# A change to a kernel

A Trainium2 kernel in Tile for eight cores. Each change is traced through the code before it is run; then its result is given, and at the end why.

## The inputs

From the reference program:

~~~python
D_MODEL = 1024
BATCH = 1
SEQ = 512
DEPTH = 2
D_MIX = 1024
MLA_HEADS = 8
QK_NOPE = 64
QK_ROPE = 32
QK_HEAD = QK_NOPE + QK_ROPE
V_HEAD = 64
Q_LORA = 384
KV_LORA = 256
MLA_WIDTH = MLA_HEADS * V_HEAD
ROPE_THETA = 10000.0
Q_BLOCK = 128
POOL_WINDOWS = (2, 4, 8, 16)
POOL_GROUPS = len(POOL_WINDOWS)
POOL_WIDTH = D_MIX - MLA_WIDTH
POOL_GROUP_DIM = POOL_WIDTH // POOL_GROUPS
D_IN = Q_LORA + KV_LORA + QK_ROPE + POOL_WIDTH
D_FF = 2816
EPS = 1e-6
kernel_name = "hybrid_mla_pool_macaron_encoder"
_drawn_inputs = setup_float32
def setup_float32(seed: int = 0) -> dict:
    key = jax.random.key(0)
    ks = jax.random.split(key, 20)
    f32 = jnp.float32
    def w(k, shape, fan_in):
        return jax.random.normal(k, shape, f32) * (fan_in ** -0.5)
    def gain(k, shape):
        return 1.0 + 0.02 * jax.random.normal(k, shape, f32)
    return {
        "x": jax.random.normal(ks[0], (BATCH, SEQ, D_MODEL), f32),
        "ffn1_norm": gain(ks[1], (DEPTH, D_MODEL)),
        "ffn1_w_gu": w(ks[2], (DEPTH, D_MODEL, 2 * D_FF), D_MODEL),
        "ffn1_w_down": w(ks[3], (DEPTH, D_FF, D_MODEL), D_FF),
        "mix_norm": gain(ks[4], (DEPTH, D_MODEL)),
        "w_in": w(ks[5], (DEPTH, D_MODEL, D_IN), D_MODEL),
        "q_lat_norm": gain(ks[6], (DEPTH, Q_LORA)),
        "kv_lat_norm": gain(ks[7], (DEPTH, KV_LORA)),
        "w_uq": w(ks[8], (DEPTH, Q_LORA, MLA_HEADS * QK_HEAD), Q_LORA),
        "w_uk": w(ks[9], (DEPTH, KV_LORA, MLA_HEADS * QK_NOPE), KV_LORA),
        "w_uv": w(ks[10], (DEPTH, KV_LORA, MLA_HEADS * V_HEAD), KV_LORA),
        "q_norm": gain(ks[11], (DEPTH, QK_HEAD)),
        "k_norm": gain(ks[12], (DEPTH, QK_HEAD)),
        "w_pool": w(ks[13], (DEPTH, POOL_GROUPS, POOL_GROUP_DIM, POOL_GROUP_DIM), POOL_GROUP_DIM),
        "pool_scale": gain(ks[14], (DEPTH, POOL_WIDTH)),
        "w_out": w(ks[15], (DEPTH, D_MIX, D_MODEL), D_MIX),
        "ffn2_norm": gain(ks[16], (DEPTH, D_MODEL)),
        "ffn2_w_gu": w(ks[17], (DEPTH, D_MODEL, 2 * D_FF), D_MODEL),
        "ffn2_w_down": w(ks[18], (DEPTH, D_FF, D_MODEL), D_FF),
    }
def setup_float32(seed=0):
    import zlib
    import numpy as np
    out = dict(_drawn_inputs(seed))
    spreads = {}
    factors = {'ffn1_norm': 4.879,
     'mix_norm': 3.926,
     'q_lat_norm': 8.0,
     'kv_lat_norm': 8.0,
     'q_norm': 8.0,
     'k_norm': 8.0,
     'pool_scale': 4.023,
     'ffn2_norm': 6.246}
    for name, (base, spread) in spreads.items():
        noise = np.random.default_rng([zlib.crc32(name.encode()), seed]).standard_normal(out[name].shape)
        drawn = base * np.exp(spread * noise) if base else spread * noise
        out[name] = __import__('jax').numpy.asarray(drawn.astype(out[name].dtype))
    for name, factor in factors.items():
        out[name] = (out[name] * factor).astype(out[name].dtype)
    return out
def setup_inputs():
    return {k: jnp.asarray(v).astype(jnp.bfloat16) for k, v in setup_float32(0).items()}
~~~

## The kernel

This version passes the check below. Parts that the changes do not touch are left out, as marked.

~~~python
import numpy as np
import ml_dtypes
import concourse.bass as bass
from concourse import mybir
ALL = ("core_a", "core_b", "hbm")
BF = mybir.dt.bfloat16
F32 = mybir.dt.float32
F16 = mybir.dt.float16
I32 = mybir.dt.int32
ACT = mybir.ActivationFunctionType
ALU = mybir.AluOpType
AX = mybir.AxisListType
GROUPS = [list(range(8))]
EPS = 1e-6
HID = 352
LAT = {"P": 0.2, "V": 0.13, "S": 0.2}
# ... lines 17 to 33 left out
def _band_table():
    out = np.zeros((8, 128, 5, 128), np.float32)
    for core in range(8):
        w = (2, 4, 8, 16)[core // 2]
        left, right = w // 2, w - 1 - w // 2
        full = np.zeros((512, 512), np.float32)
        for i in range(512):
            lo, hi = max(i - left, 0), min(i + right + 1, 512)
            full[lo:hi, i] = 1.0 / (hi - lo)
# ... lines 43 to 46 left out
class Ev:
    def __init__(self):
        self.t = None
class Sched:
    def __init__(self):
        self.free = {"P": 0.0, "V": 0.0, "S": 0.0}
        self.threads = []
        self.n = 0
    def spawn(self, gen, t, prio=0):
        ev = Ev()
        self.n += 1
        self._next({"gen": gen, "prio": prio, "n": self.n, "ev": ev}, t, None)
        return ev
    def _next(self, th, t, eng):
        self.now = t + LAT.get(eng, 0.0)
        try:
            th["req"] = th["gen"].send(eng)
        except StopIteration:
            th["ev"].t = self.now
            return
        if isinstance(th["req"], tuple):
            th["req"], th["sp"] = {th["req"][0]: th["req"][1]}, th["req"][2] if len(th["req"]) > 2 else 0
        else:
            th["sp"] = 0
        same = eng == "P" and isinstance(th["req"], dict) and "P" in th["req"]
        th["t"] = t if same else self.now
        self.threads.append(th)
    def run(self):
        while self.threads:
            best = None
            for th in self.threads:
                r = th["req"]
                if isinstance(r, Ev):
                    if r.t is None:
                        continue
                    key = (max(th["t"], r.t), -1, 0, th["n"])
                    eng = None
                elif isinstance(r, float):
                    key, eng = (th["t"] + r, -1, 0, th["n"]), None
                else:
                    eng = min(r, key=lambda e: max(th["t"], self.free[e]) + r[e])
                    key = (max(th["t"], self.free[eng]), th["sp"], th["prio"], th["n"])
                if best is None or key < best[0]:
                    best = (key, th, eng)
            key, th, eng = best
            self.threads.remove(th)
            if eng is None:
                self._next(th, key[0], None)
            else:
                end = key[0] + th["req"][eng]
                self.free[eng] = end
                self._next(th, end, eng)
def kernel(tc, ins, outs):
    nc = tc.nc
    v, s, pe, sp = nc.vector, nc.scalar, nc.tensor, nc.sync
    out = outs[0]
    ident_d = nc.inline_tensor(np.eye(128).astype(ml_dtypes.bfloat16), name="ident_tab")
    rope_d = nc.inline_tensor(_rope_table(), name="rope_tab")
    band_d = nc.inline_tensor(_band_table(), name="band_tab")
    sc = Sched()
    with (
        tc.sbuf_pool(name="const", bufs=1) as cp,
        tc.sbuf_pool(name="wts", bufs=1) as wp,
        tc.sbuf_pool(name="act", bufs=2) as ap,
        tc.sbuf_pool(name="st", bufs=2) as stp,
        tc.psum_pool(name="ps", bufs=1) as pp,
    ):
        def bank(tag, dtype=F32, shape=None):
# ... lines 115 to 137 stand in the diff
        wdn = [wp.tile([128, 3, 1024], BF, name=f"wdn{i}") for i in range(3)]
        for w in wgu:
            nc.gpsimd.memset(w[:, :, :, HID:384], 0.0)
        def load_gu(f):
            l, key = f // 2, ("ffn1", "ffn2")[f % 2]
            src = ins[key + "_w_gu"][l].rearrange("(c p) n -> p c n", p=128)
            for cc in range(4):
                for h in range(2):
                    sp.dma_start(
                        out=wgu[f % 3][:, cc * 2 : cc * 2 + 2, h, 0:HID],
                        in_=src[:, cc * 2 : cc * 2 + 2, bass.ds(pid * HID + h * 2816, HID)],
                    )
        def load_dn(f):
            l, key = f // 2, ("ffn1", "ffn2")[f % 2]
            dsrc = ins[key + "_w_down"][l]
            for t in range(2):
                sp.dma_start(out=wdn[f % 3][:, t, :], in_=dsrc[t * 128 : t * 128 + 128, :])
            sp.dma_start(out=wdn[f % 3][0:96, 2, :], in_=dsrc[256:352, :])
        rope = cp.tile([128, 4, 64], F32, name="rope")
        band = cp.tile([128, 5, 128], BF, name="band")
        mixw = [{}, {}]
        def load_mix(l):
            m = mixw[l]
            m["uqb"] = wp.tile([128, 3, 96], BF, name=f"wuqb{l}")
            sp.dma_start(out=m["uqb"][:], in_=ins["w_uq"][l].rearrange("(t p) n -> p t n", p=128))
            m["ukvb"] = wp.tile([128, 2, 128], BF, name=f"wukvb{l}")
            sp.dma_start(out=m["ukvb"][:, :, 0:64], in_=ins["w_uk"][l].rearrange("(t p) n -> p t n", p=128))
            sp.dma_start(out=m["ukvb"][:, :, 64:128], in_=ins["w_uv"][l].rearrange("(t p) n -> p t n", p=128))
            m["latg"] = wp.tile([128, 5], BF, name=f"latg{l}")
            sp.dma_start(out=m["latg"][:, 0:3], in_=ins["q_lat_norm"][l].rearrange("(t p) -> p t", p=128))
            sp.dma_start(out=m["latg"][:, 3:5], in_=ins["kv_lat_norm"][l].rearrange("(t p) -> p t", p=128))
            m["qkb"] = wp.tile([128, 2, 96], BF, name=f"qkgb{l}")
            sp.dma_start(out=m["qkb"][:, 0, :], in_=ins["q_norm"][l].partition_broadcast(128))
            sp.dma_start(out=m["qkb"][:, 1, :], in_=ins["k_norm"][l].partition_broadcast(128))
            m["pool"] = wp.tile([128, 64], BF, name=f"wpool{l}")
            sp.dma_start(out=m["pool"][:], in_=ins["w_pool"][l, 0])
            m["psb"] = wp.tile([128, 1], BF, name=f"psb{l}")
            sp.dma_start(out=m["psb"][64:128, :], in_=ins["pool_scale"][l].unsqueeze(1))
            m["out"] = wp.tile([128, 1024], BF, name=f"wout{l}")
            sp.dma_start(out=m["out"][0:64, :], in_=ins["w_out"][l, bass.ds(pid * 64, 64), :])
# ... lines 178 to 191 stand in the diff
        load_mix(0)
        load_gu(1)
        load_dn(1)
        load_gu(2)
        load_dn(2)
        load_mix(1)
        def prep_mix(l):
            m = mixw[l]
            E = lambda dv, ds: {"V": dv, "S": ds}
            def ev(e, dst, src, scale=None):
                if e == "S":
                    s.activation(dst, src, ACT.Copy, scale=1.0 if scale is None else scale)
                elif scale is None:
                    v.tensor_copy(dst, src)
                else:
                    v.tensor_scalar(dst, src, scale, None, ALU.mult)
            lg = wp.tile([128, 5], F32, name=f"latgf{l}")
            ev((yield E(0.07, 0.2)), lg[:], m["latg"][:])
            m["uq"] = wp.tile([128, 3, 128], F16, name=f"wuq{l}")
            m["ukv"] = wp.tile([128, 2, 128], F16, name=f"wukv{l}")
            for t in range(3):
                ev((yield E(0.15, 0.2)), m["uq"][:, t, 0:96], m["uqb"][:, t, :], lg[:, t : t + 1])
            for t in range(2):
                ev((yield E(0.15, 0.2)), m["ukv"][:, t, :], m["ukvb"][:, t, :], lg[:, 3 + t : 4 + t])
            ev((yield E(0.1, 0.2)), m["uq"][:, :, 96:112], m["uq"][:, :, 80:96])
            ev((yield E(0.1, 0.2)), m["uq"][:, :, 112:128], m["uq"][:, :, 64:80])
            m["ps"] = wp.tile([128, 1], F32, name=f"pscale{l}")
            ev((yield E(0.07, 0.2)), m["ps"][64:128, :], m["psb"][64:128, :])
            g = wp.tile([128, 2, 96], F32, name=f"qkg{l}")
            ev((yield E(0.15, 0.2)), g[:, 0, :], m["qkb"][:, 0, :], 1.0 / 16)
            ev((yield E(0.15, 0.2)), g[:, 1, :], m["qkb"][:, 1, :], float(np.sqrt(96.0)))
            tab = wp.tile([128, 4, 256], F32, name=f"qktab{l}")
            for i, o_pe, o_n in ((0, 64, 0), (1, 128, 192)):
                bc = lambda a, b: g[:, i, a:b].unsqueeze(1).to_broadcast([128, 4, b - a])
                yield ("V", 0.35)
                v.tensor_copy(tab[:, :, o_n : o_n + 64], bc(0, 64))
                yield ("V", 0.25)
                v.tensor_tensor(tab[:, :, o_pe : o_pe + 32], rope[:, :, 0:32], bc(64, 96), ALU.mult)
                yield ("V", 0.15)
                v.tensor_tensor(tab[:, :, o_pe + 32 : o_pe + 48], rope[:, :, 32:48], bc(80, 96), ALU.mult)
                yield ("V", 0.15)
                v.tensor_tensor(tab[:, :, o_pe + 48 : o_pe + 64], rope[:, :, 48:64], bc(64, 80), ALU.mult)
            m["tab"] = tab
        def rsqrt(val, n, o):
            y = stp.tile([128, n], I32, tag=f"rs0_{n}", bufs=4, name="rs0")
            yield ("V", 0.08)
            v.tensor_scalar(y[:], val.bitcast(I32), -0.5, float(0x5F1FFFF9), ALU.mult, ALU.add)
            y = y[:].bitcast(F32)
            for it, (k0, k1) in enumerate(((-0.703952253, 0.703952253 * 2.38924456), (-0.5, 1.5))):
                a = stp.tile([128, n], F32, tag=f"rsa_{n}", bufs=4, name="rsa")
                b = stp.tile([128, n], F32, tag=f"rsb_{n}", bufs=4, name="rsb")
                y1 = stp.tile([128, n], F32, tag=f"rsy_{n}_{it}", bufs=4, name="rsy")
                yield ("V", 0.08)
                v.tensor_tensor(a[:], y, y, ALU.mult)
                yield ("V", 0.08)
                v.scalar_tensor_tensor(b[:], a[:], k0, val, ALU.mult, ALU.mult)
                yield ("V", 0.08)
                v.scalar_tensor_tensor(y1[:], b[:], k1, y, ALU.add, ALU.mult)
                y = y1[:]
            o[0] = y
        def broadcast(dst, src, stream, **pat):
            with tc.collective(replica_groups=GROUPS, shared_outs=[dst], sems=1, stream=stream) as cc:
                (sem,) = cc.sems
                inc = cc.remote_dma_broadcast_einops(dst, src, remote_sem=sem, **pat)
                cc.wait_inc(sem, inc, acquire=[dst])
        def copy(e, dst, src, **kw):
            if e == "S":
                s.activation(dst, src, ACT.Copy, **kw)
            else:
                v.tensor_copy(dst, src)
        xT, xa = {}, {}
        def norm_gather(j, kind, l):
            x = xT[j]
            sq = ap.tile([128, 8, 16], BF, tag=f"sq{j}", bufs=1, name="sq")
            yield ("S", 0.2)
            s.activation(sq[:], x[:], ACT.Square)
            xg = ap.tile([128, 8, 16], F32, tag=f"xg{j}", bufs=1, name="xg")
            g = gains[:, kind, l, :].unsqueeze(2).to_broadcast([128, 8, 16])
            def gained():
                yield gready
                yield ("V", 0.2)
                v.tensor_tensor(xg[:], x[:], g, ALU.mult)
            sc.spawn(gained(), sc.now - 0.15, -1)
            ps = bank(f"a{j}", F32, [128, 16])
            yield ("P", 0.25, -2)
            for c in range(8):
                pe.matmul(ps[:], lhsT=ones[:], rhs=sq[:, c, :], start=(c == 0), stop=(c == 7))
            val = stp.tile([128, 16], F32, tag="val", bufs=4, name="val")
            yield ("V", 0.08)
            v.tensor_scalar(val[:], ps[:], 1.0 / 1024, EPS, ALU.mult, ALU.add)
            o = [None]
            yield from rsqrt(val[:], 16, o)
            xn = ap.tile([128, 8, 16], F16, tag=f"xn{j}", bufs=2, name="xn")
            yield ("V", 0.2)
# ... lines 286 to 294 stand in the diff
                e = yield (eng or {"S": 0.48, "V": 0.6})
                src = ps[:].rearrange("p c (S r) -> p S c r", r=16)
                copy(e, part[:, :, hf * 4 : hf * 4 + 4, :], src)
            for hf in range(2):
                ps = bank(("a", "b")[hf] + str(j), F32, [128, 4, 128])
                yield ("P", dur * 4, pr)
                for c in range(4):
                    mm(ps[:, c, :], hf * 4 + c)
                evs.append(sc.spawn(evac(ps, hf, None), sc.now))
            yield evs[0]
            yield evs[1]
# ... lines 306 to 324 stand in the diff
            w, x = wgu[f % 3], xa[j]
            gp, up = bank(f"a{j}", F32, [128, 3, 128]), bank(f"b{j}", F32, [128, 3, 128])
            th = ap.tile([128, 3, 128], F32, tag="th", bufs=3, name="th")
            sg = ap.tile([128, 3, 128], F32, tag="sg", bufs=3, name="sg")
            h = ap.tile([128, 3, 128], F16, tag=f"h{j}", bufs=1, name="h")
            def silu(t0, t1):
                n = t1 - t0
                yield ("S", 0.05 + 0.105 * n)
                s.activation(th[:, t0:t1], gp[:, t0:t1], ACT.Tanh, scale=0.5)
                yield ("V", 0.06 + 0.135 * n)
                v.scalar_tensor_tensor(sg[:, t0:t1], th[:, t0:t1], 1.0, gp[:, t0:t1], ALU.add, ALU.mult)
                yield ("V", 0.06 + 0.135 * n)
                v.scalar_tensor_tensor(h[:, t0:t1], sg[:, t0:t1], 1.0 / 32, up[:, t0:t1], ALU.mult, ALU.mult)
            evs = []
            for t in range(3):
                for hh, ps in ((0, gp), (1, up)):
                    yield ("P", 0.53, pr)
                    for c in range(8):
# ... lines 343 to 349 stand in the diff
                if t == 1:
                    evs.append(sc.spawn(silu(0, 2), sc.now))
                if t == 2:
                    evs.append(sc.spawn(silu(2, 3), sc.now))
            yield evs[0]
            yield evs[1]
            if j == 1 and f % 2 == 0:
                pgo[f // 2].t = sc.now
            def mm(ps, c):
                for t in range(3):
                    k = 128 if t < 2 else 96
                    pe.matmul(
                        ps,
                        lhsT=wdn[f % 3][0:k, t, c * 128 : c * 128 + 128],
                        rhs=h[0:k, t, :],
# ... lines 365 to 371 stand in the diff
            d = {"front": [Ev() for _ in range(4)], "prow_ev": [Ev() for _ in range(4)]}
            d["prow"] = wp.tile([128, 4, 128], F16, name=f"prow{l}")
            d["qT"] = wp.tile([128, 4, 128], F16, name=f"qT{l}")
            d["kT"] = wp.tile([128, 4, 128], F16, name=f"kT{l}")
            d["vb"] = wp.tile([128, 4, 66], F16, name=f"vb{l}")
            d["qk"] = wp.tile([128, 4, 2, 97], F16, name=f"qk{l}")
            nc.gpsimd.memset(d["kT"][96:97, :, :], -1.0)
            nc.gpsimd.memset(d["vb"][:, :, 64:65], 1.0)
# ... lines 380 to 433 stand in the diff
            tq = ap.tile([128, 256], F32, tag="tq", bufs=4, name="tq")
            def sumsq(col, lo, hi):
                junk = ap.tile([128, 96], BF, tag="junk", bufs=4, name="junk")
                yield ("S", 0.25)
                s.activation(junk[:, 0 : hi - lo], ph[:, lo:hi], ACT.Square, accum_out=ss[:, col : col + 1])
            def gainrope():
                yield ("V", 0.34)
                v.tensor_tensor(tq[:], ph[:, 0:256], m["tab"][:, j, :], ALU.mult)
                pv = tq[:, 64:192].rearrange("p (a b) -> p a b", a=2)
                yield ("V", 0.1)
                v.tensor_tensor(pv[:, :, 0:32], pv[:, :, 0:32], pv[:, :, 32:64], ALU.add)
            t0 = sc.now
            eq = [sc.spawn(sumsq(*a), t0) for a in ((1, 128, 160), (2, 192, 256), (0, 0, 96))]
            val = stp.tile([128, 3], F32, tag="val3", bufs=4, name="val3")
            tt = stp.tile([128, 4], F32, tag="tt", bufs=4, name="tt")
            yield ("V", 0.08)
            v.tensor_tensor(tt[:, 0:2], ph[:, 320:322], epsc[:], ALU.add)
            yield ("V", 0.08)
            v.tensor_copy(val[:, 1:2], tt[:, 1:2])
            eg = sc.spawn(gainrope(), sc.now)
            ep = sc.spawn(prow(), sc.now)
            for e in eq:
                yield e
            yield ("V", 0.08)
            v.scalar_tensor_tensor(tt[:, 2:3], ss[:, 1:2], tt[:, 1:2], ss[:, 2:3], ALU.mult, ALU.add)
            yield ("V", 0.08)
            v.scalar_tensor_tensor(val[:, 0:1], tt[:, 0:1], EPS, ss[:, 0:1], ALU.mult, ALU.add)
            yield ("V", 0.08)
            v.scalar_tensor_tensor(val[:, 2:3], tt[:, 1:2], 96.0 * EPS, tt[:, 2:3], ALU.mult, ALU.add)
            o = [None]
            yield from rsqrt(val[:], 3, o)
            r = o[0]
            qk = d["qk"]
            yield eg
            def kscale():
                yield ("V", 0.08)
                v.scalar_tensor_tensor(tt[:, 3:4], r[:, 2:3], tt[:, 1:2], r[:, 1:2], ALU.mult, ALU.mult)
                yield ("V", 0.08)
                v.tensor_scalar(qk[:, j, 1, 64:96], tq[:, 128:160], tt[:, 3:4], None, ALU.mult)
            ek = sc.spawn(kscale(), sc.now)
            def vscale():
                yield ("S", 0.2)
                s.activation(d["vb"][:, j, 0:64], ph[:, 256:320], ACT.Copy, scale=r[:, 1:2])
            def qscale():
                yield ("V", 0.1)
                v.tensor_scalar(qk[:, j, 0, 0:96], tq[:, 0:96], r[:, 0:1], None, ALU.mult)
            eqs = sc.spawn(qscale(), sc.now)
            yield ("S", 0.2)
            s.activation(qk[:, j, 1, 0:64], tq[:, 192:256], ACT.Copy, scale=r[:, 2:3])
            evv = sc.spawn(vscale(), sc.now)
# ... lines 484 to 486 left out
            pt = bank(f"b{j}", F16, [96, 2, 128])
            yield ("P", 0.14, 1)
            pe.transpose(pt[:, 1, :], qk[:, j, 1, 0:96], id16[:])
            pe.transpose(pt[:, 0, :], qk[:, j, 0, 0:96], id16[:])
            yield ("S", 0.16)
            s.activation(d["kT"][0:96, j, :], pt[:, 1, :], ACT.Copy)
            yield ("V", 0.12)
            v.tensor_copy(d["qT"][0:96, j, :], pt[:, 0, :])
            yield evv
        def attend(l, j):
            m, d = mixw[l], mx[l]
            qk, qT, kT, vb, prow = d["qk"], d["qT"], d["kT"], d["vb"], d["prow"]
            ay = ap.tile([128, 128], F16, tag=f"ay{j}", bufs=1, name="ay")
            def pool():
                pm = bank(f"b{j}", F32, [128, 128])
                terms = [(j, 0 if j == 0 else (2 if j == 3 else 1))]
                if j < 3:
                    terms.append((j + 1, 3))
                if j > 0:
                    terms.append((j - 1, 4))
                yield ("P", 0.2, 3)
                for n, (jj, b) in enumerate(terms):
                    pe.matmul(pm[:], lhsT=prow[:, jj, :], rhs=band[:, b, :], start=(n == 0), stop=(n == len(terms) - 1))
                mxd = ap.tile([128, 128], F16, tag="mxd", bufs=4, name="mxd")
                yield ("S", 0.16)
                s.activation(mxd[:], pm[:], ACT.Copy)
                py = bank(f"b{j}", F32, [128, 128])
                yield ("P", 0.07, 3)
                pe.matmul(py[64:128, :], lhsT=m["pool"][:], rhs=mxd[:], start=True, stop=True)
                yield ("S", 0.25)
                s.activation(ay[64:128, :], py[64:128, :], ACT.Copy, scale=m["ps"][64:128, :])
            pd = sc.spawn(pool(), sc.now, 3)
            ps = bank(f"a{j}", F32, [128, 512])
            yield ("P", 0.27, 2)
            pe.matmul(ps[:], lhsT=qT[0:96, j, :], rhs=kT[0:96, :, :], start=True, stop=True)
            yield ("V", 0.6)
            v.tensor_reduce(qk[:, j, 0, 96:97], ps[:], AX.X, ALU.max)
            pt = bank(f"a{j}", F16, [97, 128])
            yield ("P", 0.07, 1)
            pe.transpose(pt[:], qk[:, j, 0, :], id16[:])
            yield ("V", 0.1)
            v.tensor_copy(qT[96:97, j, :], pt[96:97, :])
            yield pd
            st = bank(f"b{j}", F32, [128, 4, 128])
            yield ("P", 0.27, 1)
            for t in range(4):
                pe.matmul(st[:, t, :], lhsT=kT[0:97, t, :], rhs=qT[0:97, j, :], start=True, stop=True)
            pT = ap.tile([128, 4, 128], F16, tag=f"pT{j}", bufs=1, name="pT")
            yield ("S", 0.48)
            s.activation(pT[:], st[:], ACT.Exp, scale=16.0)
            po = bank(f"a{j}", F32, [128, 65])
            yield ("P", 0.15, 1)
            for t in range(4):
                pe.matmul(po[:], lhsT=pT[:, t, :], rhs=vb[:, t, 0:65], start=(t == 0), stop=(t == 3))
            rc = stp.tile([128, 1], F32, tag="rc", bufs=4, name="rc")
            yield ("V", 0.07)
            v.reciprocal(rc[:], po[:, 64:65])
            av = ap.tile([128, 64], F16, tag="av", bufs=4, name="av")
            yield ("V", 0.12)
            v.tensor_scalar(av[:], po[:, 0:64], rc[:], None, ALU.mult)
            pa = bank(f"a{j}", F16, [64, 128])
            yield ("P", 0.07, 1)
            pe.transpose(pa[:], av[:], id16[:])
            yield ("V", 0.12)
            v.tensor_copy(ay[0:64, :], pa[:])
            def mm(dst, c):
                pe.matmul(dst, lhsT=m["out"][:, c * 128 : c * 128 + 128], rhs=ay[:], start=True, stop=True)
            yield from evac_reduce(j, mm, 0.07, id16, 4)
        gready = Ev()
# ... lines 556 to 561 stand in the diff
            v.memset(epsc[:, 1:2], EPS)
            gps = bank("b0", BF, [128, 48])
            yield ("P", 0.1)
            pe.transpose(gps[:], gsrc[:], ident[0:48, 0:48])
# ... lines 566 to 590 stand in the diff
                yield from front(l, j)
                mx[l]["front"][j].t = sc.now
# ... lines 593 to 599 stand in the diff
            yield ("P", 0.1)
            pe.transpose(pt[:], xo[:].rearrange("p r c -> p (r c)"), ident[:])
            xr = ap.tile([128, 128], BF, tag=f"xr{j}", bufs=1, name="xr")
            yield ("V", 0.12)
            v.tensor_copy(xr[:], pt[:])
            fin = ap.tile([128, 8, 128], BF, tag=f"fin{j}", bufs=1, name="fin")
            broadcast(fin[:], xr[:], f"ag{j}", repeat="R p f -> S p R f")
            sp.dma_start(
                out=out[0, j * 128 : j * 128 + 128, :].rearrange("(R r) (c d) -> (r c) R d", r=16, c=8),
                in_=fin[:],
            )
        def reload():
            for e in mx[0]["front"]:
                yield e
# ... lines 614 to 619 stand in the diff
        ET = mybir.EngineType
# ... lines 621 to 627 stand in the diff
~~~

## The check

Each version is built for the chip and then run in the instruction-level simulator with its race detector on. The run must end, and the outputs must be finite and agree with the reference within bounds. A version can fail by a data race, a semaphore race, a deadlock, NaN or inf, wrong values, a read of memory that it has not written, or a refusal by the build. The simulator fills memory that was never written with NaN and refuses most reads of bytes that still belong to an earlier tile. Tile gives a tile its slot at its first write; tiles of one tag take their slots in the order in which the code first writes them, while other ready work may be reordered; a deadlock over slots is found when the kernel is built.

## Change 1, to the kernel above

~~~diff
--- before.py
+++ after.py
@@ -115,23 +115,21 @@
             return pp.tile(shape or [128, 512], dtype, tag=tag, bufs=1, name="bk" + tag)
         ident = cp.tile([128, 128], BF, name="ident")
         s.dma_start(out=ident[:], in_=ident_d[:, :])
-        pid = nc.sync.partition_id()
-        x0 = cp.tile([128, 4, 128], BF, name="x0")
-        for j in range(4):
-            sp.dma_start(
-                out=x0[:, j, :],
-                in_=ins["x"][0, bass.ds(pid * 16 + 128 * j, 16), :].rearrange("r (c d) -> (r c) d", c=8),
-            )
+        xrow = [cp.tile([128, 1024], BF, name=f"xrow{j}") for j in range(4)]
+        sp.dma_start(out=xrow[0][:], in_=ins["x"][0, 0:128, :])
         gsrc = cp.tile([48, 128], BF, name="gsrc")
         for n, key in enumerate(("ffn1_norm", "mix_norm", "ffn2_norm")):
             s.dma_start(
                 out=gsrc[n * 16 : n * 16 + 16, :], in_=ins[key][:, :].rearrange("l (c d) -> (l c) d", c=8)
             )
+        pid = nc.sync.partition_id()
+        x0 = cp.tile([128, 4, 128], BF, name="x0")
         id16 = cp.tile([128, 128], F16, name="id16")
         id8 = cp.tile([128, 128], F16, name="id8")
-        sel = cp.tile([128, 64], F16, name="sel")
+        sel = cp.tile([128, 2, 64], F16, name="sel")
         ones = cp.tile([128, 128], BF, name="ones")
         lones = cp.tile([128, 2], BF, name="lones")
+        warm = cp.tile([128, 128], BF, name="warm")
         epsc = cp.tile([128, 2], F32, name="epsc")
         gains = cp.tile([128, 3, 2, 8], F32, name="gains")
         wgu = [wp.tile([128, 8, 2, 384], BF, name=f"wgu{i}") for i in range(3)]
@@ -178,14 +176,28 @@
             sp.dma_start(out=m["out"][64:128, :], in_=ins["w_out"][l, bass.ds(pid * 64 + 512, 64), :])
         wlat = wp.tile([128, 8, 768], BF, name="wlat")
         wrow = wp.tile([128, 8, 128], BF, name="wrow")
+        wls = wp.tile([128, 8, 128], BF, name="wls")
+        nc.gpsimd.memset(wls[:, :, 80:96], 0.0)
         def load_in(l):
             wic = ins["w_in"][l].rearrange("(c p) n -> p c n", p=128)
+            wlt = ins["w_in"][l][:, 0:640].rearrange("(c p) (t n) -> p c t n", p=128, n=128)
+            for t in range(5):
+                sp.dma_start(out=wls[:, :, t * 16 : t * 16 + 16], in_=wlt[:, :, t, bass.ds(pid * 16, 16)])
+            sp.dma_start(out=wls[:, :, 96:128], in_=wic[:, :, 640:672])
             for cc in range(4):
                 sp.dma_start(out=wlat[:, cc * 2 : cc * 2 + 2, :], in_=wic[:, cc * 2 : cc * 2 + 2, 0:768])
             sp.dma_start(out=wrow[:], in_=wic[:, :, bass.ds((pid // 2) * 128 + 672, 128)])
-            mixw[l]["lat"], mixw[l]["row"] = wlat, wrow
+            mixw[l].update(lat=wlat, row=wrow, ls=wls)
         load_gu(0)
+        sp.dma_start(out=xrow[1][:], in_=ins["x"][0, 128:256, :])
         load_dn(0)
+        for j in range(2, 4):
+            sp.dma_start(out=xrow[j][:], in_=ins["x"][0, j * 128 : j * 128 + 128, :])
+        for j in range(4):
+            sp.dma_start(
+                out=x0[:, j, :],
+                in_=ins["x"][0, bass.ds(pid * 16 + 128 * j, 16), :].rearrange("r (c d) -> (r c) d", c=8),
+            )
         sp.dma_start(out=rope[:], in_=rope_d[:, :, :])
         sp.dma_start(out=band[:], in_=band_d[bass.ds(pid, 1), :, :, :].rearrange("o p b f -> (o p) b f"))
         load_in(0)
@@ -286,9 +298,53 @@
             v.tensor_tensor(xn[:], xg[:], o[0].unsqueeze(1).to_broadcast([128, 8, 16]), ALU.mult)
             dst = ap.tile([128, 8, 128], F16, tag=f"xa{j}", bufs=2, name="xa")
             broadcast(dst[:], xn[:].rearrange("p c r -> p (c r)"), f"ag{j}", repeat="R p f -> S p R f")
-            xa[j] = dst
+            xa[j] = lambda c: dst[:, :, c * 16 : c * 16 + 16]
             yield 3.5
-        def evac_reduce(j, mm, dur, idm, pr, last=False):
+        def first_norm(j):
+            xr = xrow[j]
+            junk = ap.tile([128, 1024], BF, tag="xjunk", bufs=2, name="xjunk")
+            ss = stp.tile([128, 1], F32, tag="xss", bufs=4, name="xss")
+            yield ("S", 1.0)
+            s.activation(junk[:], xr[:], ACT.Square, accum_out=ss[:])
+            val = stp.tile([128, 1], F32, tag="xval", bufs=4, name="xval")
+            yield ("V", 0.08)
+            v.tensor_scalar(val[:], ss[:], 1.0 / 1024, EPS, ALU.mult, ALU.add)
+            o = [None]
+            yield from rsqrt(val[:], 1, o)
+            xs = ap.tile([128, 8, 128], F16, tag="xs", bufs=2, name="xs")
+            yield ("V", 0.35)
+            v.tensor_scalar(xs[:].rearrange("p c d -> p (c d)"), xr[:], o[0], None, ALU.mult)
+            pt = bank(f"a{j}", F16, [128, 8, 128])
+            dst = ap.tile([128, 8, 128], F16, tag=f"xa{j}", bufs=2, name="xa")
+            g = gains[:, 0, 0, :]
+            yield gready
+            evs = []
+            def ev_v():
+                yield ("V", 0.62)
+                v.tensor_tensor(
+                    dst[:, 0:4, :], pt[:, 0:4, :], g[:, 0:4].unsqueeze(2).to_broadcast([128, 4, 128]), ALU.mult
+                )
+            def ev_s():
+                for c in range(4, 8):
+                    yield ("S", 0.2)
+                    s.activation(dst[:, c, :], pt[:, c, :], ACT.Copy, scale=g[:, c : c + 1])
+            for hf in range(2):
+                yield ("P", 0.45)
+                for c in range(hf * 4, hf * 4 + 4):
+                    pe.transpose(pt[:, c, :], xs[:, c, :], id16[:])
+                evs.append(sc.spawn((ev_v, ev_s)[hf](), sc.now))
+            for e in evs:
+                yield e
+            xa[j] = lambda c: dst[:, c, :]
+        def load_xT(j):
+            pt = bank(f"b{j}", BF, [128, 128])
+            yield ("P", 0.1)
+            pe.transpose(pt[:], x0[:, j, :], ident[:])
+            t = ap.tile([128, 8, 16], F32, tag=f"xT{j}", bufs=2, name="xT")
+            yield ("V", 0.2)
+            v.tensor_copy(t[:], pt[:].rearrange("p (r c) -> p c r", c=8))
+            xT[j] = t
+        def evac_reduce(j, mm, dur, idm, pr, last=False, on_pe=True):
             part = ap.tile([128, 8, 8, 16], F16, tag=f"part{j}", bufs=1, name="part")
             evs = []
             def evac(ps, hf, eng):
@@ -306,19 +362,25 @@
             recv = ap.tile([128, 8, 128], F16, tag=f"recv{j}", bufs=2, name="recv")
             broadcast(recv[:], part[:].rearrange("p S c r -> p S (c r)"), f"aa{j}", rearrange="R p S f -> S p R f")
             yield 2.6
-            red = bank(f"a{j}", F32, [128, 128])
-            yield ("P", 0.53, -1)
-            for r in range(8):
-                pe.matmul(red[:], lhsT=idm[:], rhs=recv[:, r, :], start=(r == 0), stop=(r == 7))
+            if on_pe:
+                red = bank(f"a{j}", F32, [128, 128])
+                yield ("P", 0.53, -1)
+                for r in range(8):
+                    pe.matmul(red[:], lhsT=idm[:], rhs=recv[:, r, :], start=(r == 0), stop=(r == 7))
+            else:
+                red = ap.tile([128, 128], F32, tag=f"red{j}", bufs=1, name="red")
+                yield ("V", 1.14)
+                v.tensor_reduce(red[:], recv[:].rearrange("p R f -> p f R"), AX.X, ALU.add)
+            k = 8.0 if idm is id8 and not on_pe else 1.0
             yield ("V", 0.2)
             rv = red[:].rearrange("p (c r) -> p c r", c=8)
             if last:
                 xo = ap.tile([128, 16, 8], BF, tag=f"xo{j}", bufs=1, name="xo")
-                v.tensor_tensor(xo[:].rearrange("p r c -> p c r"), rv, xT[j][:], ALU.add)
+                v.scalar_tensor_tensor(xo[:].rearrange("p r c -> p c r"), rv, k, xT[j][:], ALU.mult, ALU.add)
                 xT[j] = xo
                 return
             xn = ap.tile([128, 8, 16], F32, tag=f"xT{j}", bufs=2, name="xT")
-            v.tensor_tensor(xn[:], rv, xT[j][:], ALU.add)
+            v.scalar_tensor_tensor(xn[:], rv, k, xT[j][:], ALU.mult, ALU.add)
             xT[j] = xn
         def ffn(f, j, last=False):
             pr = 10 + 10 * f
@@ -343,7 +405,7 @@
                         pe.matmul(
                             ps[:, t, :],
                             lhsT=w[:, c, hh, t * 128 : t * 128 + 128],
-                            rhs=x[:, :, c * 16 : c * 16 + 16],
+                            rhs=x(c),
                             start=(c == 0),
                             stop=(c == 7),
                         )
@@ -365,7 +427,7 @@
                         start=(t == 0),
                         stop=(t == 2),
                     )
-            yield from evac_reduce(j, mm, 0.2, id8, pr - 5, last)
+            yield from evac_reduce(j, mm, 0.2, id8, pr - 5, last, on_pe=(f != 1 and j > 1))
         pgo = [Ev(), Ev()]
         mx = []
         for l in range(2):
@@ -380,54 +442,83 @@
             mx.append(d)
         def front(l, j):
             m, d, x = mixw[l], mx[l], xa[j]
-            zl = bank(f"a{j}", F32, [128, 4, 128])
-            zb = bank(f"b{j}", F32, [128, 3, 128])
-            la = ap.tile([128, 8, 128], F16, tag=f"la{j}", bufs=1, name="la")
             lsq = ap.tile([128, 5, 128], BF, tag=f"lsq{j}", bufs=1, name="lsq")
+            evs = []
             def z(ps, w):
                 for c in range(8):
-                    pe.matmul(ps, lhsT=w[:, c, :], rhs=x[:, :, c * 16 : c * 16 + 16], start=(c == 0), stop=(c == 7))
-            evs = []
-            def evac(src, lo, hi, nsq):
-                n = hi - lo
-                e = yield {"S": 0.05 + 0.107 * n, "V": 0.06 + 0.135 * n}
-                copy(e, la[:, lo:hi, :], src)
-                if nsq:
-                    yield ("V", 0.06 + 0.067 * nsq)
-                    v.tensor_tensor(lsq[:, lo : lo + nsq], la[:, lo : lo + nsq], la[:, lo : lo + nsq], ALU.mult)
+                    pe.matmul(ps, lhsT=w[:, c, :], rhs=x(c), start=(c == 0), stop=(c == 7))
             pr = 18 + 20 * l
-            for t in range(4):
+            if j < 3:
+                zb = bank(f"b{j}", F32, [128, 2, 128])
+                yield ("P", 0.53, pr - 3)
+                z(zb[:, 0, :], m["ls"])
+                lb = ap.tile([128, 2, 128], F16, tag=f"lb{j}", bufs=1, name="lb")
+                e = yield {"S": 0.16, "V": 0.2}
+                copy(e, lb[:, 0, :], zb[:, 0, :])
+                lt = ap.tile([128, 5, 128], F16, tag=f"la{j}", bufs=1, name="la")
+                broadcast(
+                    lt[:], lb[0:80, 0, :], f"la{j}", repeat="R (t j) f -> S (R j) t f", sizes={"t": 5}
+                )
+                arrive = sc.now + 3.2
                 yield ("P", 0.53, pr)
-                z(zl[:, t, :], m["lat"][:, :, t * 128 : t * 128 + 128])
-                if t == 1:
-                    evs.append(sc.spawn(evac(zl[:, 0:2], 0, 2, 2), sc.now))
-            evs.append(sc.spawn(evac(zl[:, 2:4], 2, 4, 2), sc.now))
-            for t in range(2):
-                yield ("P", 0.53, pr)
-                z(zb[:, t, :], m["lat"][:, :, 512 + t * 128 : 640 + t * 128])
-            yield ("P", 0.53, pr)
-            z(zb[:, 2, :], m["row"][:])
-            evs.append(sc.spawn(evac(zb[:], 4, 7, 1), sc.now))
-            yield evs[0]
-            yield evs[1]
+                z(zb[:, 1, :], m["row"])
+                e = yield {"S": 0.16, "V": 0.2}
+                copy(e, lb[:, 1, :], zb[:, 1, :])
+                la, kpe, ksel, zt = lt, lb[:, 0, :], sel[:, 1, :], lb[:, 1, :]
+                if arrive > sc.now:
+                    yield float(arrive - sc.now)
+                def squares():
+                    yield ("V", 0.4)
+                    v.tensor_tensor(lsq[:], la[:], la[:], ALU.mult)
+                evs = [sc.spawn(squares(), sc.now)] * 3
+            else:
+                zl = bank(f"a{j}", F32, [128, 4, 128])
+                zb = bank(f"b{j}", F32, [128, 3, 128])
+                la = ap.tile([128, 8, 128], F16, tag=f"la{j}", bufs=1, name="la")
+                def evac(src, lo, hi, nsq):
+                    n = hi - lo
+                    e = yield {"S": 0.05 + 0.107 * n, "V": 0.06 + 0.135 * n}
+                    copy(e, la[:, lo:hi, :], src)
+                    if nsq:
+                        yield ("V", 0.06 + 0.067 * nsq)
+                        v.tensor_tensor(lsq[:, lo : lo + nsq], la[:, lo : lo + nsq], la[:, lo : lo + nsq], ALU.mult)
+                for t in range(4):
+                    yield ("P", 0.53, pr)
+                    z(zl[:, t, :], m["lat"][:, :, t * 128 : t * 128 + 128])
+                    if t == 1:
+                        evs.append(sc.spawn(evac(zl[:, 0:2], 0, 2, 2), sc.now))
+                evs.append(sc.spawn(evac(zl[:, 2:4], 2, 4, 2), sc.now))
+                for t in range(2):
+                    yield ("P", 0.53, pr)
+                    z(zb[:, t, :], m["lat"][:, :, 512 + t * 128 : 640 + t * 128])
+                evs.append(sc.spawn(evac(zb[:, 0:2], 4, 6, 1), sc.now))
+                kpe, ksel, zt = la[:, 5, :], sel[:, 0, :], la[:, 6, :]
+                yield evs[0]
+                yield evs[1]
             ph = bank(f"a{j}", F32, [128, 322])
-            zr = None
             yield ("P", 0.07 * 3, 1)
             for t in range(3):
                 pe.matmul(ph[:, 0:128], lhsT=la[:, t, :], rhs=m["uq"][:, t, :], start=(t == 0), stop=(t == 2))
+            if j < 3:
+                yield evs[0]
             for t in range(3):
                 pe.matmul(ph[:, 320:321], lhsT=lsq[:, t, :], rhs=lones[:, 0:1], start=(t == 0), stop=(t == 2))
             yield evs[2]
             yield ("P", 0.07 * 4, 1)
             for t in range(2):
                 pe.matmul(ph[:, 192:320], lhsT=la[:, 3 + t, :], rhs=m["ukv"][:, t, :], start=(t == 0), stop=(t == 1))
-            pe.matmul(ph[:, 128:192], lhsT=la[0:32, 5, :], rhs=sel[0:32, :], start=True, stop=True)
+            pe.matmul(ph[:, 128:192], lhsT=kpe, rhs=ksel, start=True, stop=True)
             for t in range(2):
                 pe.matmul(ph[:, 321:322], lhsT=lsq[:, 3 + t, :], rhs=lones[:, 1:2], start=(t == 0), stop=(t == 1))
             def prow():
+                if j == 3:
+                    yield ("P", 0.53, 1)
+                    z(zb[:, 2, :], m["row"])
+                    yield ("S", 0.16)
+                    s.activation(zt, zb[:, 2, :], ACT.Copy)
                 zr = bank(f"b{j}", F32, [128, 128])
                 yield ("P", 0.07, 1)
-                pe.matmul(zr[:], lhsT=la[:, 6, :], rhs=id16[:], start=True, stop=True)
+                pe.matmul(zr[:], lhsT=zt, rhs=id16[:], start=True, stop=True)
                 yield ("S", 0.16)
                 s.activation(d["prow"][:, j, :], zr[:], ACT.Copy)
             ss = stp.tile([128, 4], F32, tag="ss", bufs=4, name="ss")
@@ -556,6 +647,7 @@
         def consts():
             yield ("V", 0.1)
             v.memset(ones[:], 1.0)
+            v.memset(warm[:], 1.0)
             v.memset(lones[:, 0:1], 0.25)
             v.memset(lones[:, 1:2], 1.0 / 256)
             v.memset(epsc[:, 0:1], 96.0 * EPS)
@@ -566,25 +658,22 @@
             yield ("V", 0.1)
             v.tensor_copy(gains[:].rearrange("p a b c -> p (a b c)"), gps[:])
             gready.t = sc.now
-            yield 3.0
             yield ("V", 0.2)
             v.tensor_copy(id16[:], ident[:])
             yield ("V", 0.2)
             v.tensor_scalar(id8[:], ident[:], 8.0, None, ALU.mult)
-            yield ("V", 0.2)
-            v.tensor_copy(sel[:, 0:32], ident[:, 0:32])
-            v.tensor_copy(sel[:, 32:48], ident[:, 16:32])
-            v.tensor_copy(sel[:, 48:64], ident[:, 0:16])
+            for i in range(2):
+                yield ("V", 0.2)
+                for o, a, n in ((0, 0, 32), (32, 16, 16), (48, 0, 16)):
+                    v.tensor_copy(sel[:, i, o : o + n], ident[:, i * 96 + a : i * 96 + a + n])
         def chunk(j):
-            pt = bank(f"a{j}", BF, [128, 128])
-            yield ("P", 0.1)
-            pe.transpose(pt[:], x0[:, j, :], ident[:])
-            t = ap.tile([128, 8, 16], F32, tag=f"xT{j}", bufs=2, name="xT")
-            yield ("V", 0.2)
-            v.tensor_copy(t[:], pt[:].rearrange("p (r c) -> p c r", c=8))
-            xT[j] = t
             for l in range(2):
-                yield from norm_gather(j, 0, l)
+                if l == 0:
+                    yield from first_norm(j)
+                    yield ffn0[j]
+                else:
+                    yield from norm_gather(j, 0, l)
+                stage[(2 * l, j)].t = sc.now
                 yield from ffn(2 * l, j)
                 yield from norm_gather(j, 1, l)
                 yield prepped[l]
@@ -593,7 +682,9 @@
                 for e in mx[l]["front"]:
                     yield e
                 yield from attend(l, j)
+                stage[("x", l, j)].t = sc.now
                 yield from norm_gather(j, 2, l)
+                stage[(2 * l + 1, j)].t = sc.now
                 yield from ffn(2 * l + 1, j, l == 1)
             xo = xT[j]
             pt = bank(f"a{j}", BF, [128, 128])
@@ -614,6 +705,21 @@
             load_in(1)
             load_gu(3)
             load_dn(3)
+        stage = {}
+        for f in range(4):
+            for j in range(4):
+                stage[(f, j)] = Ev()
+        for l in range(2):
+            for j in range(4):
+                stage[("x", l, j)] = Ev()
+        def keep_warm(begin, end):
+            if begin is not None:
+                yield begin
+            ps = bank("b0", F32, [128, 128])
+            while end.t is None:
+                yield ("P", 0.1, 99)
+                if end.t is None:
+                    pe.matmul(ps[:], lhsT=warm[:], rhs=warm[:], start=True, stop=True)
         def late(gen, t):
             yield t
             yield from gen
@@ -621,7 +727,12 @@
         with tc.manual_schedule(engines={ET.PE, ET.Activation, ET.DVE}):
             sc.spawn(consts(), 0.0, 0)
             prepped = [sc.spawn(late(prep_mix(l), pgo[l]), 0.0, 9) for l in range(2)]
+            ffn0 = [Ev() for _ in range(4)]
+            ffn0[0].t = ffn0[1].t = ffn0[2].t = ffn0[3].t = 0.0
             for j in range(4):
-                sc.spawn(chunk(j), 0.3 + 0.4 * j, j)
+                sc.spawn(chunk(j), (0.3, 3.0, 6.5, 8.0)[j], j)
+                sc.spawn(late(load_xT(j), 9.0 + 0.1 * j), 0.0, 8)
+            for l in range(2):
+                sc.spawn(keep_warm(stage[("x", l, 0)], stage[(2 * l + 1, 0)]), 0.0, 99)
             sc.spawn(reload(), 0.0, 9)
             sc.run()
~~~

### Trace

1. Hunks in order.
 - Loads: `xrow[j]` [128,1024] BF, `x0` moved, `sel` to [128,2,64], new `warm`.
 - `wls` [128,8,128], padding memset, five slices plus rope columns.
 - `xa[j]` becomes a function; new `first_norm` (banks a{j}), `load_xT` (banks b{j}).
 - `evac_reduce` gains `on_pe` and `k`.
 - `ffn` uses `x(c)` and passes `on_pe`.
 - `front` gets a broadcast branch for j<3 (stream la{j}, tags lb{j}, la{j}).
 - `consts` fills `warm` and both `sel` planes and drops the 3.0 delay.
 - `chunk` calls `first_norm` and sets `stage`; `keep_warm` writes bank b0.
 - Spawns: chunks start at (0.3, 3.0, 6.5, 8.0); `load_xT(j)` at 9.0+0.1j.

2. Loads. `xrow[j]` is filled by row DMAs at `x[0, j*128 : ...]`, all before the threads run. `pid` is defined after `xrow[0]`, whose source does not use it, and before `x0`, `load_gu` and `load_in`. `gsrc` is still written before its transpose. Closed.

3. `wls` contents. Slices t*16..t*16+16 for t=0..4 fill 0..80, the memset fills 80..96, and the rope DMA fills 96..128. Every column is written. Core R holds latents t*128+R*16+j at row t*16+j, and `"R (t j) f -> S (R j) t f"` places them at partition R*16+j, block t. That is the layout `uq` expects. The source splits its partition dim into t and j. The Trainium skill warns that an SBUF DMA pattern stepping partitions in a later dim mis-addresses, and the printed lines do not show how the helper cuts its DMAs. This stays an open risk.

4. `sel`. For i=1 the columns come from `ident[:, 96+a ...]`, so rows 96..127 pass rope features with the 16-swap and rows 0..95 are zero. For i=0 rows 0..31 pass and the rest are zero, against `la[:, 5, :]`, which is fully written in the j=3 branch by `zb[:, 0:2]` going to 4..6. All 128 rows are written. Closed.

5. `first_norm`. `pt` is F16 [128,8,128], 2048 bytes, exactly one bank. A transpose output dtype equals its input F16. `xs` is scaled per partition by `o[0]` [128,1], rows being tokens, and gains go per partition after the transpose. Values agree with `norm_gather`.

6. `evac_reduce` off PE: `tensor_reduce` over R, then k=8.0 for `id8` and 1.0 for `id16`. The silu path divides by 32 instead of 2 twice over, and the 8 stays the same as in the `id8` matmul. The output `red` is F32 in SBUF. Consistent.

7. `keep_warm` on b0. It runs from the "x" stage of chunk 0 to its `stage[(2l+1, 0)]`. Meanwhile chunk 0 is in `norm_gather`, which uses a0. The matmul is guarded by a second `if end.t is None`, and the next b0 user is created after `end.t` is set. No b0 tile interleaves with it.

8. `load_xT(0)` also takes b0. Is it certain to fall outside the life of another b0 tile? The times must be run. PE, ACT and DVE keep their emitted order under `manual_schedule`. `consts` on V: 0–0.1, gains 0.53–0.63, id16 0.76–0.96, id8 1.09–1.29, sel 1.42–1.62 and 1.75–1.95.

9. Chunk 0. The square on S runs 0.3–1.3, ready at 1.5. `val` waits for sel and runs 1.62–1.70, ready 1.83. The first `rsqrt` op waits for the second sel copy and runs 1.95–2.03, ready 2.16. Six more at 0.21 each give 3.42. The scaling runs 3.42–3.77, ready 3.90. Transposes on P run 3.90–4.35 and 4.35–4.80. `ev_v` runs 4.55–5.17. `ev_s` starts at 5.00 with four steps of 0.2 plus 0.2 latency, ready 6.60. `ffn0[0].t` is 0.0 and adds nothing, so `ffn(0,0)` begins at 6.60.

10. Chunk 1. S runs 3.0–4.0, ready 4.2. `val` at 4.20, `rs0` at 4.41, and the next op at 4.62 waits for `ev_v`, giving 5.17–5.25. Five more ops give 6.43, the scaling ends at 6.78, ready 6.91. Its transposes have sp 0.

11. PE from 6.60. The ffn units have sp `pr` = 10.
 - unit 1 (gp, t=0): 6.60–7.13.
 - chunk 1 transposes, sp 0: 7.13–7.58 and 7.58–8.03.
 - unit 2 (up, t=0): 8.03–8.56, the first write of `up` on tag b0.
 - unit 3 (gp, t=1): 8.56–9.09.
 - At 9.0 `late` releases `load_xT(0)`, whose request `yield ("P", 0.1)` has sp 0. At 9.09 its key (9.09, 0, 8) beats chunk 0's (9.09, 10, 0).
 So `pe.transpose(pt[:], x0[:, 0, :], ident[:])` is emitted between unit 2 and unit 4.

12. Consequence. `bank("b0")` is `bufs=1`. `pt`'s first write needs the slot of `up`. `up` is released only after units 4 and 6 (`ps[:, t, :]` for t=1, 2) and the `silu` reads of `up`. Units 4 and 6 follow the transpose in the fixed PE order. The transpose waits for a release that depends on matmuls behind it on the same engine: a cycle.

13. How sensitive is this to the timing? Without chunk 1's interruption the units would start at 6.60, 7.13, 7.66, 8.19, 8.72 and 9.25, and the request at 9.0 would still come before unit 6. Host times are deterministic, as `Sched` uses only the printed constants. The estimates need not match the chip, because they alone fix the order.

14. Other chunks, briefly. `load_xT(1)`, (2) and (3) are ready at 9.1, 9.2 and 9.3. Chunk 1's `ev_s` begins at 8.23 and needs at least 1.6, so its `up` on b1 starts after 9.8. Chunks 2 and 3 are later still. Only b0 collides.

15. Weighing. The b0 cycle is certain from the printed scheduler and is found while building, before any value is computed. The partition split of the `la{j}` broadcast in step 3 would come later, if at all. The forecast is a deadlock over the single slot of tag b0, between `up` of `ffn(0, 0)` and `pt` of `load_xT(0)`.

Verdict before the run: it deadlocks (chance of passing: 6 in 100).

### Result

The version was refused by the build.

~~~text
ValueError: Not enough space for pool "act" with 104.5 kb per partition, max_allocated=0 in MemoryType.SB. There was 95.09375 kb per partition left
Pool allocated at kernel.py:129
~~~

## Trying a fix

Pool `act` asks 104.5 KB per partition; 95.09375 is what `const` and `wts` leave. Its tags recount to 107008 bytes. The change adds `xjunk` 4096, `xs` 4096, `red{j}` 2048 and `lb{j}` 1536, saves 2304 on `la{j}`, and takes 10.375 KB more for `xrow`, `wls`, `warm` and `sel`. Pool `st`, about 3.5 KB, must also fit, so 12.9 KB has to go. `junk` and `xs` are dead before `part{j}` is written in the same chunk, and `fin` comes after the last use of `xa{j}`; sharing those tags frees 16 KB without shortening any overlap between chunks. Steps 11 and 12 hold as well: `load_xT(0)` would enter `b0` between writes of `up`. Running it inside `chunk`, ahead of `ffn`, removes that hidden cycle.

~~~diff
--- before.py
+++ after.py
@@ -303,5 +303,5 @@
         def first_norm(j):
             xr = xrow[j]
-            junk = ap.tile([128, 1024], BF, tag="xjunk", bufs=2, name="xjunk")
+            junk = ap.tile([128, 1024], BF, tag=f"part{j}", bufs=1, name="xjunk")
             ss = stp.tile([128, 1], F32, tag="xss", bufs=4, name="xss")
             yield ("S", 1.0)
@@ -312,5 +312,5 @@
             o = [None]
             yield from rsqrt(val[:], 1, o)
-            xs = ap.tile([128, 8, 128], F16, tag="xs", bufs=2, name="xs")
+            xs = ap.tile([128, 8, 128], F16, tag=f"part{j}", bufs=1, name="xs")
             yield ("V", 0.35)
             v.tensor_scalar(xs[:].rearrange("p c d -> p (c d)"), xr[:], o[0], None, ALU.mult)
@@ -671,4 +671,5 @@
                 if l == 0:
                     yield from first_norm(j)
+                    yield from load_xT(j)
                     yield ffn0[j]
                 else:
@@ -694,5 +695,5 @@
             yield ("V", 0.12)
             v.tensor_copy(xr[:], pt[:])
-            fin = ap.tile([128, 8, 128], BF, tag=f"fin{j}", bufs=1, name="fin")
+            fin = ap.tile([128, 8, 128], BF, tag=f"xa{j}", bufs=2, name="fin")
             broadcast(fin[:], xr[:], f"ag{j}", repeat="R p f -> S p R f")
             sp.dma_start(
@@ -732,5 +733,4 @@
             for j in range(4):
                 sc.spawn(chunk(j), (0.3, 3.0, 6.5, 8.0)[j], j)
-                sc.spawn(late(load_xT(j), 9.0 + 0.1 * j), 0.0, 8)
             for l in range(2):
                 sc.spawn(keep_warm(stage[("x", l, 0)], stage[(2 * l + 1, 0)]), 0.0, 99)
~~~

`act` falls to 88.5 KB; with about 3.5 KB for `st` it needs 92 of 95.09 KB. Each shared slot passes between tiles that one chunk uses in sequence, and `fin` stays on stream `ag{j}` with `xa{j}`. The transpose in `load_xT` is emitted before the first write of `up`, so `b0` has no cycle. What remains untested is the new `la{j}` broadcast, whose source splits partitions, and the shifted order on the engines. Chance of passing: 66 in 100.

The patched version passed the check.

The pass confirms that the space fault is cured: `act` and `st` now both fit. It does not isolate the `load_xT` hunk, so the `b0` cycle is unproven by any run, nor was the patched version run on a chip. That hunk gives up the late start at 9.0: each chunk's first `ffn` now comes behind its `x0` load, transpose and copy. Sharing tags gives up none of the change.

## Why change 1 failed

A pool must fit in what the earlier pools leave, and `st` must still fit after `act`. The first half comes from the message, the sizes from the code, and the roughly 208 KiB per partition from the Trainium skill's SBUF page. Before the change `act` came to 95.25 KiB and about 105.5 KiB was left, so some 10 KiB of slack, of which `st` took 2 to 3 KiB, protected these lines.

On a chip. The build refuses this version, so no program exists and nothing reaches a chip.

The trace in hindsight. No step added up SBUF. Step 1 gave shapes for `xrow` and `wls` and named `warm`, but turned none into bytes, and left out the new tags `xjunk`, `xs` and `red`. Step 2 closed `xrow` on who fills it, and step 5 closed `first_norm` on PSUM size and values. Space was assumed. The printed `const` and `wts` tiles sum to about 112.75 KiB, so `act` alone already goes past 208.

Steps 8 to 12 followed a slot cycle on `b0` between `up` and `load_xT(0)`. Step 15 called it certain and forecast it as the fault, but the build stopped on space. Whether that cycle would also have stopped the build was not run. The patched version does not have that interleaving.

The partition split of the `la{j}` broadcast, left open in step 3, stands in the patched version too. That pass settles nothing about the chip.

Step 6 explains the scale wrongly. `1.0 / 32` is 1/2 for the tanh form times 1/16, and 8 is that 16 undone times the weight 1/2 with which the feed-forward output is added.

Step 14 lets `ev_s` of chunk 1 begin at 8.23. The square of chunk 3 holds S from 8.0 to 9.0, so it begins at 9.0. The bound of 9.8 for `up` on `b1` still holds.

To carry over. When a change adds full-width [128, 1024] tiles or new tags to a kernel with large resident weights, sum every pool as bytes times `bufs` against the roughly 208 KiB per partition before tracing schedules.
